# A change to a kernel

A Trainium2 kernel in Tile. Each change is traced through the code before it is run; then its result is given, and at the end why.

## The inputs

From the reference program:

~~~python
D_MODEL = 1024
BATCH = 1
SEQ = 512
DEPTH = 1
EPS = 1e-6
POOL_WINDOWS = (2, 4, 8, 16)
POOL_GROUPS = 4
POOL_WIDTH = D_MODEL // 2
POOL_GROUP_DIM = POOL_WIDTH // POOL_GROUPS
DN_HEADS = 8
DN_HEAD_DIM = 128
DN_WIDTH = DN_HEADS * DN_HEAD_DIM
CONV_WIDTH = 4
CHUNK = 64
PEER_HEADS = 8
N_KEYS = 128
N_EXPERTS = N_KEYS * N_KEYS
PEER_TOPK = 16
PEER_HALF = 128
PEER_QUERY_DIM = 2 * PEER_HALF
PEER_BLOCK = 64
SPLIT_POINTS = (
    POOL_WIDTH,
    POOL_WIDTH + 3 * DN_WIDTH,
    POOL_WIDTH + 4 * DN_WIDTH,
    POOL_WIDTH + 4 * DN_WIDTH + DN_HEADS,
    POOL_WIDTH + 4 * DN_WIDTH + 2 * DN_HEADS,
    POOL_WIDTH + 4 * DN_WIDTH + 2 * DN_HEADS + D_MODEL,
)
IN_COLS = POOL_WIDTH + 4 * DN_WIDTH + 2 * DN_HEADS + 2 * D_MODEL
HEAD_DIM = 64
NSA_HEADS = 8
NSA_KV_HEADS = 2
SWA_HEADS = 8
SWA_KV_HEADS = 2
CMP_BLOCK = 32
CMP_STRIDE = 16
CMP_HIDDEN = 256
SLC_BLOCK = 64
N_SELECT = 16
NSA_WINDOW = 512
SWA_WINDOW = 128
Q_BLOCK = 128
RMS_EPS = 1e-6
NEG = -1e30
def setup_inputs(seed=0):
    out = dict(first_inputs(seed))
    for name, value in second_inputs(seed + 1).items():
        if name != "x":
            out[name + "_2"] = value
    return out
def setup_inputs(seed=0):
    import zlib
    import numpy as np
    out = dict(_drawn_inputs(seed))
    spreads = {}
    factors = {'b_ada_2': 4.03, 'g_post_2': 2.67, 'pe_cmp_k_2': 64.0, 'pe_cmp_v_2': 8.0}
    for name, (base, spread) in spreads.items():
        noise = np.random.default_rng([zlib.crc32(name.encode()), seed]).standard_normal(out[name].shape)
        drawn = base * np.exp(spread * noise) if base else spread * noise
        out[name] = __import__('jax').numpy.asarray(drawn.astype(out[name].dtype))
    for name, factor in factors.items():
        out[name] = (out[name] * factor).astype(out[name].dtype)
    return out
~~~

## The kernel

This version passes the check below. Parts that the changes do not touch are left out, as marked.

~~~python
from contextlib import ExitStack
import numpy as np
import concourse.bass as bass
import concourse.tile as tile
from concourse import mybir
from concourse._compat import with_exitstack
F32 = mybir.dt.float32
F16 = mybir.dt.float16
BF16 = mybir.dt.bfloat16
I32 = mybir.dt.int32
U32 = mybir.dt.uint32
AF = mybir.ActivationFunctionType
ALU = mybir.AluOpType
AX = mybir.AxisListType
PSUM = bass.MemoryType.PSUM
DRAM = bass.MemoryType.DRAM
P = 128
S = 512
D = 1024
KD = 8
NH = 8
# ... lines 22 to 24 left out
PAIRS = [(a, b) for a in range(16) for b in range(16) if (a + 1) * (b + 1) <= 16]
GSC = 16384.0
NPAIR = len(PAIRS)
FIRST = [16, 24, 29, 33, 36, 38, 40, 42, 43, 44, 45, 46, 47, 48, 49, 1000]
PAIR_ROWS = [(0, 1, 16), (1, 1, 8), (2, 1, 5), (3, 1, 4), (4, 1, 3), (5, 3, 2), (8, 8, 1)]
PC = {}
# ... lines 31 to 51 left out
def shape_constants():
    p = np.arange(P)
    c1 = np.zeros((P, NC1), np.float32)
    def put(c, t, name, v):
        o, w = t[name]
        v = np.asarray(v, np.float32)
        c[: v.shape[0], o:o + w] = v.reshape(v.shape[0], w)
# ... lines 59 to 63 left out
    for l in range(7):
        b = 1 << l
        i, j = p[:, None] // b, p[None, :] // b
        lv.append((i % 2 == 1) & (j == i - 1))
# ... lines 68 to 84 left out
    for name, v in (("slope", slopes), ("nslope", -slopes), ("islope", 1 / slopes)):
        put(c2, C2, name, np.broadcast_to(v[None], (P, 8)))
    put(c2, C2, "qs", 0.125 / slopes[np.arange(4)[None] + 4 * (p[:, None] // 64)])
    step = np.append(np.diff([0] + FIRST)[:15], 0)
    c3 = np.concatenate([np.repeat(v, 8) for v in (np.array(FIRST), step, np.arange(16))] + [np.repeat(np.arange(P), 2)])
    return c1, c2, np.broadcast_to(c3[None], (P, c3.size)).astype(np.float16)
# ... lines 91 to 98 stand in the diff
GS, GJ, GT = (0,) * 8 + (1, 1, 1, 1), 200, (0, 0)
K0 = 6.0
URGENT = {"d1": (0, 0), "d": (50, 50), "u": (50, 50)}
TK = (1.5, 1.1, 1.0, 0.8)
@with_exitstack
def tile_model(ctx: ExitStack, tc: tile.TileContext, A, out, dbg=None, stop=None):
# ... lines 105 to 109 left out
    V, G, T = nc.vector, nc.gpsimd, nc.tensor
    side = [V]
    act = nc.scalar.activation
    cp = ctx.enter_context(tc.tile_pool(name="consts", bufs=1))
    res = ctx.enter_context(tc.tile_pool(name="resid", bufs=1))
    xp = ctx.enter_context(tc.tile_pool(name="xparts", bufs=1))
    smp = ctx.enter_context(tc.tile_pool(name="small", bufs=2))
    wp = ctx.enter_context(tc.tile_pool(name="wstream", bufs=1))
    banks = {}
    def psum_pools(stack, **sizes):
        banks.clear()
        for name, bufs in sizes.items():
            banks[name] = stack.enter_context(tc.tile_pool(name="ps" + name, bufs=bufs, space=PSUM))
    ps1 = ExitStack()
    psum_pools(ps1, pm=3, pa=4, pt=1)
    drp = ctx.enter_context(tc.tile_pool(name="dram", bufs=1, space=DRAM))
    phase = ExitStack()
    pools = {}
    def slab(name, shape=(P, 512), dt=F32):
        if pools["s"] is None:
            return pools["x"].tile([P, D], F32, tag="ring", name=name, bufs=RING)[:, :512]
        return pools["s"].tile(list(shape), dt, tag="slab", name=name)
    def ptile(name, shape, dt=F32):
        return pools["p"].tile(list(shape), dt, tag="p", name=name)
    def pm(name="pm", shape=(P, 512)):
        return banks["pm"].tile(list(shape), F32, tag="pm", name=name)
    def pa(name="pa", shape=(P, 512)):
        return banks["pa"].tile(list(shape), F32, tag="pa", name=name)
    hT = res.tile([P, KD, S], F32, name="hT")
    for i in range(4):
        nc.sync.dma_start(hT[:, 2 * i:2 * i + 2, :], A["xT"][:, 2 * i:2 * i + 2, :])
    pc = cp.tile([P, NPC], F32, name="pc")
    nc.scalar.dma_start(pc, A["pc"])
    c1 = cp.tile([P, NC1], F32, name="c1")
    nc.sync.dma_start(c1, A["c1"])
    c3 = cp.tile([P, 5 * P], F16, name="c3")
# ... lines 146 to 165 left out
    def pow2(ss, n, nm):
        sb = ss.bitcast(BF16)
        q = "pt" if "pt" in banks else "pm"
        ps = banks[q].tile([P, 1], F32, tag=q, name="ps_ss")
        for u in range(n):
            T.matmul(ps, ones_b, sb[:, 2 * u + 1:2 * u + 2], start=(u == 0), stop=(u == n - 1))
        mi = smp.tile([P, 1], I32, tag="mi", name="mi", bufs=4)
        V.tensor_scalar(mi, ps.bitcast(I32), 1, 0x7F800000, op0=ALU.logical_shift_right, op1=ALU.bitwise_and)
        sc = smp.tile([P, 2], I32, tag="sc" + nm, name="sc" + nm, bufs=(6 if nm == "w" else 1))
        V.tensor_scalar(sc[:, 0:1], mi, -1.0, float(204 << 23), op0=ALU.mult, op1=ALU.add)
        side[0].tensor_scalar(sc[:, 1:2], mi, 1.0, float(50 << 23), op0=ALU.mult, op1=ALU.add)
        f = sc.bitcast(F32)
        return f[:, 0:1], f[:, 1:2]
    seq, place = [], {}
    def plan(key, src, n, kind, group=None, usplit=False):
        place[key] = len(seq)
        seq.append(dict(key=key, src=src, n=n, kind=kind, group=group or key, usplit=usplit))
    plan("ab", A["w_ab"], 320, "split")
    for u in range(26):
        plan(("in", u), A["w_in"][u], 2048, "split")
        if u >= 14:
            plan(("ada", u - 14), A["w_ada"][u - 14], 2048, "raw")
    for u in range(2):
        plan(("pool_up", u), A["w_pool_up"][u], 2048, "split", group="pool_up")
    for u in range(4):
        plan(("dn_up", u), A["w_dn_up"][u], 2048, "split")
# ... lines 192 to 231 stand in the diff
        plan(("in2", u), A["w_in2"][u], 2048, "split")
    for src in range(2):
        plan(("in2", 2 + src), A["w_in2"][2 + src], 2048, "split")
    for u in range(4, 15):
        plan(("in2", u), A["w_in2"][u], 2048, "split")
    for u in range(2):
        plan(("nsa", u), A["w_o_nsa"][u], 2048, "split")
    for u in range(15, 19):
        plan(("in2", u), A["w_in2"][u], 2048, "split")
    for u in range(2):
        plan(("swa", u), A["w_o_swa"][u], 2048, "split")
    for u in range(4):
        plan(("out", u), A["w_out"][u], 2048, "split")
    members = {}
    for e in seq:
# ... lines 247 to 253 stand in the diff
            e = seq[at["load"]]
            e["raw"] = wp.tile([P, 2048], F32, tag="raw", name="raw", bufs=4)
            nc.sync.dma_start(e["raw"][:, :e["n"]], e["src"])
            at["load"] += 1
        if loads:
            return
        def stat():
            e = seq[at["stat"]]
            at["stat"] += 1
            if e["kind"] == "raw":
                return
            m = members[e["group"]]
            j = m.index(e)
            if j == 0:
                gstat[e["group"]] = smp.tile([P, 4], F32, tag="ss", name="ss", bufs=4)
            junk = wp.tile([P, 2048], BF16, tag="junk", name="junk", bufs=1)
            ss = gstat[e["group"]]
            act(junk[:, :e["n"]], e["raw"][:, :e["n"]], AF.Square, accum_out=ss[:, j:j + 1])
            if j == len(m) - 1:
                s, inv = pow2(ss, len(m), "w")
                for x in m:
                    x["s"], x["inv"] = s, inv
        def split_unit():
            e = seq[at["split"]]
            if e["kind"] != "raw":
                n = e["n"]
# ... lines 280 to 286 stand in the diff
                e["sp"] = sp
            at["split"] += 1
        def ahead(k):
            key = seq[at[k]]["key"]
            name = "d1" if key[0] == "d" and (key[1] < R1 or key[1] // 2 in order[1:2]) else key[0]
            p = URGENT.get(name, (0, 0))[k == "split"]
            return tc.high_priority(p) if p else ExitStack()
        while at["stat"] <= min(i + STAT, len(seq) - 1):
# ... lines 295 to 301 stand in the diff
    def need(key):
        i = place[key]
        advance(i)
        e = seq[i]
        assert e["kind"] == "raw" or "sp" in e, key
        return e
    def raw(key):
        e = need(key)
        return e["raw"][:, :e["n"]]
    def descale(e, isx, k=1.0):
        d = smp.tile([P, 1], F32, tag="dsc", name="dsc", bufs=6)
        side[0].tensor_scalar(d, e["inv"], isx, k, op0=ALU.mult, op1=ALU.mult)
        return d
    def mm3(ps, wh, wl, xh, xl, start, stop):
        T.matmul(ps, wh, xh, start=start, stop=False)
        T.matmul(ps, wh, xl, start=False, stop=False)
        T.matmul(ps, wl, xh, start=False, stop=stop)
    def proj3(ps, e, o, x):
        w = e["sp"].rearrange("p a (c k m) -> p a c k m", c=2, k=KD)
        for k in range(KD):
            mm3(ps, w[:, 0, o, k], w[:, 1, o, k], x[k][0], x[k][1], k == 0, k == KD - 1)
    def norm_add(nm, x, w=None, eng=V):
        n = x.shape[-1]
        sq = slab("sq")[:, :n]
        act(sq, x, AF.Square, scale=1.0 if w is None else w)
        if "acc" in nm:
            eng.tensor_tensor(nm["acc"], nm["acc"], sq, op=ALU.add)
        else:
            nm["acc"] = sq
    def norm_cols(nm):
        nt = nm["acc"].shape[-1] // P
        ps = pa("ps_n", (P, 4))
# ... lines 334 to 336 left out
    def rstd_cols(v):
        r = smp.tile([P, 4], F32, tag="rstd", name="rstd", bufs=6)[:, 0:v.shape[-1]]
        act(r, v, AF.Sqrt, bias=epsc, scale=1.0 / D)
        V.reciprocal(r, r)
        return r
    def cols_bcast(r):
        nt = r.shape[-1]
        ps = pa("ps_nb")
        for i in range(nt):
            T.matmul(ps[:, i * P:i * P + P], r[:, i:i + 1].to_broadcast([P, P]), ident, start=True, stop=True)
        return ps[:, 0:nt * P]
    def weight_bound(wcol, n, nm):
        jk = smp.tile([P, 16], F32, tag="wbj", name="wbj", bufs=1)
        ss = smp.tile([P, 4], F32, tag="wbs", name="wbs", bufs=1)
        V.scalar_tensor_tensor(jk[:, :n], wcol, 1.0, wcol, op0=ALU.mult, op1=ALU.mult, accum_out=ss[:, 0:1])
        return pow2(ss, 1, nm)
    def norm3_scale(wname, nm):
        w = pcol(wname)
        s, inv = weight_bound(w, 8, nm)
        sx = cp.tile([P, 3], F32, name="sx" + nm)
        V.tensor_scalar(sx[:, 0:1], s, 1.0 / 32.0, None, op0=ALU.mult)
        V.tensor_scalar(sx[:, 1:2], inv, 32.0, None, op0=ALU.mult)
        ws = cp.tile([P, 8], F32, name="ws" + nm)
        V.tensor_scalar(ws, w, sx[:, 0:1], None, op0=ALU.mult)
        return ws, sx[:, 1:2], (s, inv)
    def norm3(nm, sl, ws, each=None, pool=False):
        r = cols_bcast(rstd_cols(norm_cols(nm)))
        for k in range(KD):
# ... lines 365 to 384 left out
    pools["s"] = phase.enter_context(tc.tile_pool(name="slab1", bufs=22))
    pools["q"] = phase.enter_context(tc.tile_pool(name="q8", bufs=6))
# ... lines 387 to 391 left out
    ws, isx, _ = norm3_scale("mix_norm_w", "m")
    norm3(nrm, slice(0, S), ws, pool=True)
# ... lines 394 to 396 left out
        ps = pm("ps_in")
# ... lines 398 to 405 left out
    ps = pm("ps_ab")
# ... lines 407 to 420 left out
    def delta_gen(half, q4, k4, v4_):
        h0 = half * 4
        st = None
        yield
        for n in range(NCH):
# ... lines 426 to 429 left out
            cb = lambda t: t[:, n, h0:h0 + 4, None].to_broadcast([P, 4, P])
# ... lines 431 to 435 left out
            for r in range(4):
                g1 = gcol[:, n, h0 + r:h0 + r + 1]
# ... lines 438 to 451 left out
            L = d2
# ... lines 453 to 477 left out
            for l in range(1, 7):
                lm = slab("lm")
                G.tensor_tensor(v4(lm), v4(L), lb(l), op=ALU.mult)
                px = pa("ps_x")
# ... lines 482 to 520 left out
            if n < NCH - 1:
# ... lines 522 to 524 left out
                s2 = slab("st")
# ... lines 526 to 531 left out
                st = s2
# ... lines 533 to 544 left out
        V.scalar_tensor_tensor(ab_[r8], xa_[r8], 0.0, ab_[r8], op0=ALU.max, op1=ALU.add)
# ... lines 546 to 564 left out
        V.tensor_tensor(becol, ecol_g, bcol, op=ALU.mult)
# ... lines 566 to 606 left out
    for _ in range(GJ):
# ... lines 608 to 611 left out
    nc.scalar.dma_start(crow, bass.AP(tensor=A["c"].tensor, offset=A["c"].offset, ap=[[0, P], [1, D]]))
# ... lines 613 to 621 left out
        ps, dsc = in_tile(24 + g)
        steps(1, GT[0])
        t = slab("xa")
        act(t, ps, AF.Copy, scale=dsc)
# ... lines 626 to 631 left out
    def pool_sum(g):
# ... lines 633 to 635 left out
        while sh < win_:
            s2 = slab("psum")
# ... lines 638 to 648 left out
        ps = pa("ps_pool")
        T.matmul(ps, pwt[:, g, :], pds[g], start=True, stop=True)
        o = pds[g]
        act(o, ps, AF.Copy, scale=pcol("pool_scale")[:, g:g + 1])
# ... lines 653 to 656 left out
        act(hi, v, AF.Copy, scale=s)
        V.scalar_tensor_tensor(lo, v, s, hi, op0=ALU.mult, op1=ALU.subtract)
    for h in range(NH):
        ps, dsc = in_tile(28 + h)
# ... lines 661 to 683 left out
        ps = pa("ps_rb")
# ... lines 685 to 689 left out
        G.tensor_tensor(z, z, o, op=ALU.mult)
# ... lines 691 to 694 left out
        ps, dsc = in_tile(36 + j)
# ... lines 696 to 701 left out
        act(t, ps, AF.Sigmoid, scale=dsc)
# ... lines 703 to 747 left out
        V.tensor_scalar(c[:, 1:2], e["inv"], inv, 2.0 ** 16, op0=ALU.mult, op1=ALU.mult)
# ... lines 749 to 751 left out
    for u in range(2):
# ... lines 753 to 756 left out
        for c in range(4):
# ... lines 758 to 760 left out
            dt_ = u * 4 + c
            V.scalar_tensor_tensor(gates[dt_], ps, dsc, gates[dt_], op0=ALU.mult, op1=ALU.mult)
    merged = []
    for u in range(4):
# ... lines 765 to 769 left out
        for c in range(2):
            dt_ = u * 2 + c
# ... lines 772 to 778 left out
            merged.append((t[:, 0], t[:, 1]))
    dump("merged", gates[11])
    ws2, isx2, (s_w, inv_w) = norm3_scale("ffn_norm_w", "f")
    nrm = [{}, {}]
    dscs = {}
    def mix(u, c, sl):
        e = need(("mix", u))
        if u not in dscs:
            dscs[u] = descale(e, rg[:, 1:2])
        o = xs[u * 2 + c][:, sl]
        ps = pm("ps_mo")[:, :sl.stop - sl.start]
        proj3(ps, e, c, [(a[:, sl], b[:, sl]) for a, b in merged])
        V.scalar_tensor_tensor(o, ps, dscs[u], o, op0=ALU.mult, op1=ALU.add)
        for i, h in enumerate((HA, HB)):
# ... lines 793 to 797 left out
    for u in range(2):
        for c in range(2):
            mix(u, c, slice(0, S))
# ... lines 801 to 812 left out
    px = phase.enter_context(tc.tile_pool(name="px", bufs=1))
    pools["x"] = px
    side[0] = G
    stage1 = ExitStack()
    s1 = stage1.enter_context(tc.tile_pool(name="stage1", bufs=1))
    pools["s"] = stage1.enter_context(tc.tile_pool(name="slab2", bufs=14))
    keys = raw("keys").rearrange("p (j m) -> p j m", j=16)
    xrow = px.tile([P, D], F32, tag="row", name="xrow")
    for i in range(2):
        act(xrow[:, i * 512:i * 512 + 512], xps[i], AF.Copy, scale=isx2)
    xnd = [(a[:, P:], b[:, P:]) for a, b in xn]
    vi = s1.tile([P, 2048], F32, name="vi")
    val = vi[:, 0:1024].rearrange("p (t f h k) -> p t f h k", t=4, f=2, h=NH)
    idx = vi.bitcast(U32)[:, 1024:2048].rearrange("p (t f h k) -> p t f h k", t=4, f=2, h=NH)
    def top16(items):
        for v, w, bv, bi in items:
            V.max(bv[:, 0:8], v)
        for v, w, bv, bi in items:
            V.max_index(bi[:, 0:8], bv[:, 0:8], v)
        for v, w, bv, bi in items:
            V.match_replace(w, bv[:, 0:8], v, -3.0e38)
        for v, w, bv, bi in items:
            V.max(bv[:, 8:16], w)
        for v, w, bv, bi in items:
            V.max_index(bi[:, 8:16], bv[:, 8:16], w)
    wk = cp.tile([P, 2], F32, name="wk")
    V.tensor_scalar(wk[:, 0:1], s_w, 2.0 ** -37, None, op0=ALU.mult)
    V.tensor_scalar(wk[:, 1:2], inv_w, 2.0 ** 23, None, op0=ALU.mult)
# ... lines 841 to 886 stand in the diff
        if s < P:
            V.scalar_tensor_tensor(r, r, 1.0, xrow, op0=ALU.mult, op1=ALU.mult, accum_out=rowu[:, s:s + 1])
            if s == P - 1:
                act(rowu, rowu, AF.Gelu)
                V.tensor_tensor(rowg, rowg, rowu, op=ALU.mult)
            return
        s -= P
        g = rowg[:, s:s + 1]
        if not ysum:
            y = pools["2"].tile([P, D], F32, tag="ysum", name="ysum", bufs=1)
            V.tensor_scalar(y, r, g, None, op0=ALU.mult)
# ... lines 898 to 912 stand in the diff
    def rows_done():
        tick(1000)
        y = ysum[0]
        for i in range(2):
            ps = pa("ps_yt")
            for j in range(4):
# ... lines 919 to 988 stand in the diff
        nc.scalar.copy(i2T[:, sl], ps[:, 2 * P:3 * P])
        act(ghT[:, sl], ps[:, 0:P], AF.Copy, scale=GSC)
        V.scalar_tensor_tensor(glT[:, sl], ps[:, 0:P], GSC, ghT[:, sl], op0=ALU.mult, op1=ALU.subtract)
    def gate_chunk(ch):
        stg = [s1.tile([P, 64, 32], F32, tag="stg", name="stg", bufs=3) for _ in range(2)]
        for o8 in range(4):
            t0 = ch * 32 + o8 * 8
            B, Ah, Al = (slab(n_, (P, 4, P, 2), F16) for n_ in ("ohB", "ohA", "ohL"))
            im = iota_m[:, None].to_broadcast([P, 4, P, 2])
            col = lambda t: t[:, t0:t0 + 8].rearrange("p (q e) -> p q e", e=2)[:, :, None, :].to_broadcast([P, 4, P, 2])
            V.tensor_tensor(Ah, im, col(i1T), op=ALU.is_equal)
            V.tensor_tensor(B, im, col(i2T), op=ALU.is_equal)
            V.tensor_tensor(Al, Ah, col(glT), op=ALU.mult)
            A2 = slab("ohH", (P, 4, P, 2), F16)
# ... lines 1003 to 1016 left out
    for j in range(16):
        if j % 2 == 0:
            early(QD[j // 2])
        h, f = divmod(j, 2)
        e = need(("q", j // 2))
        if j < 2:
            if j == 0:
                qps = [pm("ps_q"), pm("ps_q")]
                for sl in (HA, HB):
                    for c in range(2):
                        proj3(qps[c][:, sl], e, c, [(a[:, sl], b[:, sl]) for a, b in xn])
            ps = qps[j]
        else:
            ps = pm("ps_q")
            proj3(ps, e, j % 2, xn)
        if "dsc" not in e:
            e["dsc"] = descale(e, isx2)
        qT = slab("pq")
        act(qT, ps, AF.Copy, scale=e["dsc"])
        ps = pa("ps_sc")
        for tt in range(4):
            T.matmul(ps[:, tt * P:(tt + 1) * P], qT[:, tt * P:(tt + 1) * P], keys[:, j, :], start=True, stop=True)
        sc, sc2 = slab("sc"), slab("sc2")
# ... lines 1040 to 1045 stand in the diff
        gelu[g] = t
    def load_gates(g, q=nc.sync):
        gt = pools["2"].tile([P, TD // 32, 4, 32], F32, tag="gt", name="gt", bufs=2)
        hf, o = divmod(g * 4, 64)
# ... lines 1050 to 1058 stand in the diff
            hi, lo = (v.rearrange("p i (c t) -> p c i t", t=32) for v in (ct[:, 0], ct[:, 1].bitcast(BF16)))
            V.scalar_tensor_tensor(t, gt, ca[:, 0:1], t, op0=ALU.mult, op1=ALU.mult)
# ... lines 1061 to 1083 stand in the diff
                norm_add(nm[2], x, pcol("final_norm_w")[:, dt_:dt_ + 1], eng=G)
            elif piece is None:
                tick(TK[1] if 2 * q >= R1 else TK[2])
    for op in PLAN.split():
        if op == "D":
# ... lines 1089 to 1124 stand in the diff
        t = smp.tile([P, 4], F32, tag="r1b", name="r1b", bufs=2)[:, :n // P]
        V.tensor_tensor(t, r1, r1, op=ALU.mult)
        V.tensor_tensor(t, t, pB, op=ALU.mult)
        r2 = rstd_cols(t)
        V.tensor_tensor(r2, r2, r1, op=ALU.mult)
        t = cols_bcast(r2)
        for k in range(KD):
            v = slab("nv")[:, :n]
            V.scalar_tensor_tensor(v, xs[k][:, sl], gss[:, k:k + 1], t, op0=ALU.mult, op1=ALU.mult)
            act(xn[k][0][:, sl], v, AF.Identity, bias=gss[:, 8 + k:9 + k])
            V.scalar_tensor_tensor(xn[k][1][:, sl], v, gss[:, 8 + k:9 + k], xn[k][0][:, sl],
# ... lines 1136 to 1142 stand in the diff
    lp = phase.enter_context(tc.tile_pool(name="late", bufs=1))
    c2 = lp.tile([P, NC2], F32, name="c2")
    nc.scalar.dma_start(c2, A["c2"])
    def k2(name):
        o, w = C2[name]
        return c2[:, o:o + w]
    def p2(ct):
        e = need(("in2", ct // 2))
        if ct < 2:
            ps = p01[ct]
        else:
            ps = pm("ps_in2")
            proj3(ps, e, ct % 2, xn)
        if "dsc" not in e:
            e["dsc"] = descale(e, ish2)
        return ps, e["dsc"]
    def tproj(ct, nm, f=AF.Copy, k=None):
        ps, dsc = p2(ct)
        if k is not None:
            d = smp.tile([P, 1], F32, tag="dq", name="dq", bufs=2)
# ... lines 1163 to 1165 left out
        act(t, ps, f, scale=dsc)
        return t
    wn = [need(("nat", u)) for u in range(2)]
    ndsc = descale(wn[0], ish2)
    vnat, gnsa = [], []
    def first(sl):
        e = need(("in2", 0))
        for c in range(2):
            proj3(p01[c][:, sl], e, c, [(a[:, sl], b[:, sl]) for a, b in xn])
    for tt in range(4):
        ps = pm("ps_nat")
        for k in range(KD):
            w = wn[k // 4]["sp"][:, :, :4 * 408].rearrange("p a (k m) -> p a k m", k=4)[:, :, k % 4, :]
            sl = slice(tt * P, (tt + 1) * P)
# ... lines 1180 to 1182 left out
            T.matmul(ps[:, 0:408], xl, w[:, 0], start=False, stop=(k == KD - 1))
        t = slab("vnat")
        act(t[:, 0:384], ps[:, 0:384], AF.Copy, scale=ndsc)
        act(t[:, 384:408], ps[:, 384:408], AF.Sigmoid, scale=ndsc)
        vnat.append(t)
        if tt == 2:
            p01 = [pa("ps_in2") for _ in range(2)]
            first(slice(0, 384))
    first(slice(384, 512))
    w1s = {}
    for src in range(2):
        for u in range(2):
            for i in range(4):
                t = slab("cmpw")
                nc.sync.dma_start(t, A["w_cmp1"][src, u][:, i * 512:i * 512 + 512])
# ... lines 1198 to 1200 left out
    nc.scalar.dma_start(wc2, A["w_cmp2"])
# ... lines 1202 to 1204 left out
    for src in range(2):
        ps, dsc = p2(src)
        pk = lp.tile([P, 2, S], F32, tag="pack", name="pack", bufs=2)
        for g in range(2):
            gs = slice(g * 64, g * 64 + 64)
# ... lines 1210 to 1218 left out
    psum_pools(ps2, pm=2, pa=3, pp=2, po=1)
# ... lines 1220 to 1252 left out
    def cmp_probs(qt):
        qsl = slice(qt * P, qt * P + P)
        pg = [pa("ps_c"), pa("ps_c")]
        for r in range(4):
            for g in range(2):
                gs = slice(g * 64, g * 64 + 64)
# ... lines 1259 to 1261 left out
        for g in range(2):
            g4 = lambda t: t.rearrange("p (r c) -> p r c", r=4)
            V.tensor_tensor(g4(s_[:, g * 124:g * 124 + 124]), g4(pg[g][:, 0:124]),
                            cmp_dist[:, qt, None, :].to_broadcast([P, 4, 31]), op=ALU.add)
        s3 = s_[:, 0:248].rearrange("p (h c) -> p h c", h=NH)
# ... lines 1267 to 1269 left out
        V.tensor_tensor(s3, s3, bc(mx), op=ALU.subtract)
# ... lines 1271 to 1277 left out
        V.tensor_tensor(s3, s3, bc(l_), op=ALU.mult)
# ... lines 1279 to 1294 left out
    def scores_a(j, qt):
        nk = (qt + 1) * P
# ... lines 1297 to 1320 left out
    def values_a(j, qt, po):
        nk = (qt + 1) * P
        mx, ss = state.pop((j, qt))
        nm = smp.tile([P, 2, 2], F32, tag="nma", name="nma", bufs=2)
        l_ = smp.tile([P, 2, 2], F32, tag="la", name="la", bufs=2)
        V.tensor_tensor(nm, mx, nsl[:, None, HP(j)].to_broadcast([P, 2, 2]), op=ALU.mult)
        for br in range(2):
            for e in range(2):
                act(ss[br, e][:, :nk], ss[br, e][:, :nk], AF.Exp, bias=nm[:, br, e:e + 1],
                    scale=2.0 ** -(j + 4 * e + 1), accum_out=l_[:, br, e:e + 1])
        V.reciprocal(l_, l_)
        gates_ = vnat[qt][:, 392:408].rearrange("p (b h) -> p b h", b=2)[:, :, HP(j)]
        V.tensor_tensor(l_, l_, gates_, op=ALU.mult)
# ... lines 1334 to 1355 left out
    def scores_b(j):
        mx = smp.tile([P, 4, 2], F32, tag="mxb", name="mxb", bufs=2)
        ss = {}
        for q2 in range(2):
            pss = [pa("ps_s"), pa("ps_s")]
            for qt in (q2 * 2, q2 * 2 + 1):
                kt0 = max(qt - 1, 0)
                nk = (qt + 1 - kt0) * P
# ... lines 1364 to 1367 left out
            for e in range(2):
                ss[q2, e] = s_ = slab("s")
                for qt in (q2 * 2, q2 * 2 + 1):
                    nk = P if qt == 0 else 256
                    c = qt % 2 * 256
                    V.tensor_tensor_reduce(out=s_[:, c:c + nk], in0=pss[e][:, c:c + nk], in1=k2("dist_swa")[:, -nk:],
                                           scale=1.0, scalar=-3.0e38, op0=ALU.add, op1=ALU.max,
                                           accum_out=mx[:, qt, e:e + 1])
        state[j, "b"] = (mx, ss)
    def values_b(j, po):
        mx, ss = state.pop((j, "b"))
        b4 = lambda t: t[:, None, HP(j)].to_broadcast([P, 4, 2])
        nm = smp.tile([P, 4, 2], F32, tag="nmb", name="nmb", bufs=2)
        l_ = smp.tile([P, 4, 2], F32, tag="lb", name="lb", bufs=2)
        es = smp.tile([P, 4, 2], F32, tag="esb", name="esb", bufs=2)
        V.tensor_tensor(mx, mx, b4(sinks), op=ALU.max)
        V.tensor_tensor(nm, mx, b4(nsl), op=ALU.mult)
        for qt in range(4):
            for e in range(2):
                nk = P if qt == 0 else 256
# ... lines 1388 to 1392 left out
        V.tensor_tensor(l_, l_, es, op=ALU.add)
        V.reciprocal(l_, l_)
        for q2 in range(2):
# ... lines 1396 to 1398 left out
            for e in range(2):
                for qt in (q2 * 2, q2 * 2 + 1):
                    nk = P if qt == 0 else 256
# ... lines 1402 to 1414 left out
        V.tensor_scalar(d, dsc, 0.5, None, op0=ALU.mult)
# ... lines 1416 to 1418 left out
        ps, dsc = p2(zc + 2 * j + ab)
        d = half(dsc)
        t = slab("zt")
        act(t, ps, AF.Tanh, scale=d)
        V.scalar_tensor_tensor(t, t, 1.0, ps, op0=ALU.add, op1=ALU.mult)
# ... lines 1424 to 1427 left out
        V.scalar_tensor_tensor(t, t, d, po, op0=ALU.mult, op1=ALU.mult)
# ... lines 1429 to 1432 left out
        ps, dsc = p2(21 + i)
        t = slab("mgate")
        act(t, ps, AF.Tanh, scale=half(dsc))
# ... lines 1436 to 1442 left out
    pos = {}
    for i, (j, x) in enumerate(units):
        if i + 1 < len(units):
            scores(units[i + 1])
        if x in (0, "b"):
            pos[j] = po = banks["po"].tile([P, 512], F32, tag="po", name="ps_o")
# ... lines 1449 to 1465 left out
    for i in range(2):
        s_, inv = pow2(o_ss[i], 4, f"o{i}")
# ... lines 1468 to 1479 left out
    for ab, nm in enumerate(("nsa", "swa")):
        for u in range(2):
# ... lines 1482 to 1492 left out
            for c in range(4):
# ... lines 1494 to 1496 left out
                dt_ = u * 4 + c
# ... lines 1498 to 1515 left out
        ps = pm("ps_out")[:, :sl.stop - sl.start]
# ... lines 1517 to 1543 left out
def layout(i):
    f = lambda a: np.asarray(a)
    L = {}
# ... lines 1547 to 1562 left out
    for nm in ("a_log", "dt_bias"):
        o, _ = PC[nm]
# ... lines 1565 to 1571 left out
    xa, qkv, z, be, al, ga, gb = np.split(w, [512, 3584, 4608, 4616, 4624, 5648], axis=1)
    t = _tiles(qkv)
    order = [part * 8 + half * 4 + r for half in range(2) for part in range(3) for r in range(4)]
# ... lines 1575 to 1582 left out
    L["w_query"] = _units(_tiles(f(i["peer_w_query"])[0]), 2)
# ... lines 1584 to 1588 left out
    up = f(i["peer_up"])[0].reshape(64, 2, P, D)
# ... lines 1590 to 1602 left out
    nat = np.concatenate([kvs[:, 128:], kvw[:, 128:], kvb[:, 128:], gn], 1)
# ... lines 1604 to 1626 left out
~~~

## The check

Each version is built for the chip and then run in the instruction-level simulator with its race detector on. The run must end, and the outputs must be finite and agree with the reference within bounds. A version can fail by a data race, a semaphore race, a deadlock, NaN or inf, wrong values, a read of memory that it has not written, or a refusal by the build. The simulator fills memory that was never written with NaN and refuses most reads of bytes that still belong to an earlier tile. Tile gives a tile its slot at its first write; tiles of one tag take their slots in the order in which the code first writes them, while other ready work may be reordered; a deadlock over slots is found when the kernel is built. The race detector takes semaphore waits and drains, with what follows from them, as order. Queue order serves between TensorE's matmuls and transposes, except in the row-tile case below; on another engine it does not order a compute instruction's write after an earlier compute instruction's read, whatever the distance. It also counts as data races, when nothing orders them, two engines on one PSUM bank and 32-partition quadrant, reads included; two matmuls from different row tiles of one tiling mode into one bank and quadrant; and two Pool instructions in which different Q7 cores both read or both write the same 16 partitions, the cores being counted from each operand's start partition. A wait on an engine's compute instruction covers its earlier compute instructions. Most reads of SBUF or PSUM bytes last written under another tensor's name are refused, padding included.

## Change 1, to the kernel above

~~~diff
--- before.py
+++ after.py
@@ -91,8 +91,9 @@
 R1 = 20
 TD = 384
 RING = 4
+SPB = 3
 GB = 3
-PLAN = "s0 D s1 D g0 D g1 D g2 D g3 D s2 D g4 D g5 D g6 D g7 D s3 g8 D g9 g10 D g11"
+PLAN = "D s1 D g0 D g1 D g2 D g3 D s2 D g4 D g5 D g6 D g7 D s3 g8 D g9 g10 D g11"
 QD = (0, 1, 1, 1, 1, 1, 1, 1)
 SL3 = 40
 DEC = 17
@@ -192,40 +193,45 @@
     for u in range(4):
         plan(("mix", u), A["w_mix_out"][u], 2048, "split")
     plan("keys", A["keys"], 2048, "raw")
-    nd = 0
-    for u in range(8):
-        for g in range(nd, nd + QD[u]):
-            for v in range(2):
-                plan(("d", g, v), A["down"][g * 2 + v], 2048, "split", group=("d", g))
-        nd += QD[u]
-        plan(("q", u), A["w_query"][u], 2048, "split")
     order, fresh = [], list(range(R1 // 2, 16))
     for i in range(R1 // 2):
         order.append(i)
         while fresh and len(order) * R1 < (i + 1) * 32:
             order.append(fresh.pop(0))
-    events = [("D", g) for g in range(R1)]
-    prep = lambda q: [("D" if g >= R1 else "L", g) for g in (2 * q, 2 * q + 1)]
-    pre = {i: prep(q) for i, q in enumerate(order)}
-    for i in range(16):
-        if i == 0:
-            events += pre[0] + [("C", order[0])] + [e for e in pre[1] if e[0] == "D"]
-            if pre[1][0][0] == "L":
-                events += pre[1]
+    early_ = lambda q: 2 * q < R1
+    halves_ = lambda q: [("D", g, u) for g in (2 * q, 2 * q + 1) for u in range(2)]
+    slots = [[[] for _ in range(4)] for _ in order]
+    for i, q in enumerate(order):
+        if i > 1 and not early_(q):
+            free = [s for w in slots[i - 2:i - 1] for s in w]
+            for j, x in enumerate(halves_(q)):
+                free[j * len(free) // 4].append(x)
+    stage2 = [("L", order[0])] + ([("L", order[1])] if early_(order[1]) else halves_(order[1])) + [("C", order[0])]
+    for i, q in enumerate(order):
         if i + 1 < 16:
-            events.append(("C", order[i + 1]))
-        if i + 2 < 16 and pre[i + 2][0][0] == "L":
-            events += pre[i + 2]
-        events.append(("U", order[i]))
-        if i + 2 < 16 and pre[i + 2][0][0] == "D":
-            events += pre[i + 2]
-    for e, g in events[nd:]:
-        if e == "D":
-            for u in range(2):
-                plan(("d", g, u), A["down"][g * 2 + u], 2048, "split", group=("d", g))
-        elif e == "U":
-            for u in range(4):
-                plan(("u", g, u), A["up"][g * 4 + u], 2048, "split", usplit=g != order[15] or u < 2)
+            stage2.append(("C", order[i + 1]))
+        if i + 2 < 16 and early_(order[i + 2]):
+            stage2.append(("L", order[i + 2]))
+        for u in range(4):
+            stage2 += [("U", q, u)] + slots[i][u]
+    def plan_down(g, u):
+        plan(("d", g, u), A["down"][g * 2 + u], 2048, "split")
+    nd = 0
+    for u in range(8):
+        for g in range(nd, nd + QD[u]):
+            plan_down(g, 0)
+            plan_down(g, 1)
+        nd += QD[u]
+        plan(("q", u), A["w_query"][u], 2048, "split")
+    for g in range(nd, R1):
+        plan_down(g, 0)
+        plan_down(g, 1)
+    for x in stage2:
+        if x[0] == "D":
+            plan_down(*x[1:])
+        elif x[0] == "U":
+            q, u = x[1:]
+            plan(("u", q, u), A["up"][q * 4 + u], 2048, "split", usplit=q != order[15] or u < 2)
     for u in range(2):
         plan(("nat", u), A["w_nat"][u], 4 * 408, "split", group="nat")
     for u in range(2):
@@ -247,7 +253,7 @@
         members.setdefault(e["group"], []).append(e)
     at = {"load": 0, "stat": 0, "split": 0}
     LOAD, STAT, SPLIT = 3, 3, 1
-    gstat = {}
+    gstat, hold = {}, [place["nat", 0]]
     rq = {"t": -K0, "in": 0, "out": 0}
     def advance(i, loads=False, split=0):
         while at["load"] <= min(i + LOAD, len(seq) - 1):
@@ -280,7 +286,7 @@
                 if e["usplit"]:
                     sp = pools["2"].tile([P, 2, 2048], F16, tag="usp", name="usp", bufs=2)
                 else:
-                    sp = wp.tile([P, 2, 2048], F16, tag="sp", name="sp", bufs=3)
+                    sp = wp.tile([P, 2, 2048], F16, tag="sp", name="sp", bufs=SPB)
                 act(sp[:, 0, :n], e["raw"][:, :n], AF.Copy, scale=e["s"])
                 rq["lo"] = V.scalar_tensor_tensor(sp[:, 1, :n], e["raw"][:, :n], e["s"], sp[:, 0, :n],
                                                   op0=ALU.mult, op1=ALU.subtract)
@@ -295,7 +301,7 @@
             with ahead("stat"):
                 stat()
         while at["split"] <= min(i + (split or SPLIT), len(seq) - 1):
-            if seq[at["split"]]["kind"] != "raw" and "s" not in seq[at["split"]]:
+            if seq[at["split"]]["kind"] != "raw" and "s" not in seq[at["split"]] or at["split"] == hold[0]:
                 break
             with ahead("split"):
                 split_unit()
@@ -841,46 +847,39 @@
     first_, step_, iota_ = (c3[:, i * P:(i + 1) * P].rearrange("p (a h) -> p a h", h=NH) for i in range(3))
     ged = drp.tile([R1, P, 4 * TD], F32, name="gedram")
     rowg = px.tile([P, P], F32, name="rowg")
-    rowi = px.tile([P, P], I32, name="rowi")
+    rowi = [px.tile([P, 64], I32, name=f"rowi{i}") for i in range(2)]
     rowu = px.tile([P, P], F32, name="rowu")
     iota_m = c3[:, 3 * P:].rearrange("p (m e) -> p m e", e=2)
     selT = s1.tile([P, 4, TD], F16, name="selT")
     i1T, i2T, ghT, glT = (selT[:, i] for i in range(4))
     gd = drp.tile([TD // 32, 2, P, 64, 32], F32, name="gdram")
-    rows_on = []
+    lim = [0]
     gelu, gts, cexp, csg, yds = {}, {}, {}, {}, {}
-    last = [0]
-    def expert_down(g):
-        if g < R1:
-            t = s1.tile([P, TD // 32, 4, 32], F32, tag="gelu", name="gelu", bufs=2)
-        else:
-            t = pools["2"].tile([P, TD // 32, 4, 32], F32, tag="gelu", name="gelu", bufs=GB)
-        gs = None
-        for i in range(4):
-            e = need(("d", g, i // 2))
-            last[0] = place["d", g, i // 2]
-            if gs is None:
-                gs = descale(e, isx2)
-                cs = smp.tile([P, 2], F32, tag="cs", name="cs", bufs=R1 + 4)
-                G.tensor_scalar(cs[:, 0:1], e["s"], wk[:, 0:1], None, op0=ALU.mult)
-                G.tensor_scalar(cs[:, 1:2], e["inv"], wk[:, 1:2], None, op0=ALU.mult)
-                csg[g] = cs
+    def expert_down(g, u):
+        if u == 0:
+            pool, n = (s1, 2) if g < R1 else (pools["2"], GB)
+            gelu[g] = pool.tile([P, TD // 32, 4, 32], F32, tag="gelu", name="gelu", bufs=n)
+        t, e = gelu[g], need(("d", g, u))
+        gs = descale(e, isx2)
+        if g // 2 not in csg:
+            csg[g // 2] = smp.tile([P, 2, 4], F32, tag="cs", name="cs", bufs=R1 // 2 + 3)
+        cs, j = csg[g // 2], g % 2 * 2 + u
+        G.tensor_scalar(cs[:, 0, j:j + 1], e["s"], wk[:, 0:1], None, op0=ALU.mult)
+        G.tensor_scalar(cs[:, 1, j:j + 1], e["inv"], wk[:, 1:2], None, op0=ALU.mult)
+        for c in range(2):
             ps = pm("ps_d")
-            proj3(ps[:, :TD], e, i % 2, xnd)
-            act(t[:, :, i], ps[:, :TD].rearrange("p (c t) -> p c t", t=32), AF.Gelu, scale=gs)
-            if rows_on:
-                tick(TK[0] if g >= R1 else TK[3], 2 * P if g >= R1 else P - 1)
-        if g < R1:
-            nc.scalar.dma_start(ged[g], t.rearrange("p c i t -> p (c i t)"))
-        else:
-            gelu[g] = t
-    LAG = 3
+            proj3(ps[:, :TD], e, c, xnd)
+            act(t[:, :, 2 * u + c], ps[:, :TD].rearrange("p (c t) -> p c t", t=32), AF.Gelu, scale=gs)
+            tick(TK[0] if g >= R1 else TK[3])
+        if g < R1 and u:
+            nc.scalar.dma_start(ged[g], gelu.pop(g).rearrange("p c i t -> p (c i t)"))
+    LAG = RING - 1
     rows_, ysum = {}, []
     def fetch(s):
         r = px.tile([P, D], F32, tag="ring", name="ring", bufs=RING)
         src = A["down_rows"] if s < P else A["up_rows"]
         G.indirect_dma_start(out=r, out_offset=None, in_=src,
-                             in_offset=bass.IndirectOffsetOnAxis(ap=rowi[:, s % P:s % P + 1], axis=0))
+                             in_offset=bass.IndirectOffsetOnAxis(ap=rowi[s % P // 64][:, s % 64:s % 64 + 1], axis=0))
         rows_[s] = r
     def row_step(s):
         r = rows_.pop(s)
@@ -898,15 +897,16 @@
             ysum.append(y)
         else:
             V.scalar_tensor_tensor(ysum[0], r, g, ysum[0], op0=ALU.mult, op1=ALU.add)
-    def tick(n, most=2 * P):
-        rq["t"] = min(rq["t"] + n, most)
-        while rq["in"] < LAG:
-            fetch(rq["in"])
-            rq["in"] += 1
-        while rq["out"] < min(int(rq["t"]), 2 * P):
-            while rq["in"] <= min(rq["out"] + LAG, 2 * P - 1):
+    def tick(n):
+        if not lim[0]:
+            return
+        rq["t"] = min(rq["t"] + n, lim[0])
+        while rq["out"] < int(rq["t"]) or rq["in"] < LAG:
+            while rq["in"] <= min(rq["out"] + LAG, lim[0] - 1):
                 fetch(rq["in"])
                 rq["in"] += 1
+            if rq["out"] >= int(rq["t"]):
+                break
             with tc.issue_after(rq["ins" if "ins" in rq else "lo"].ins):
                 row_step(rq["out"])
             rq["out"] += 1
@@ -919,70 +919,73 @@
                 T.transpose(ps[:, j * P:(j + 1) * P], y[:, (i * 4 + j) * P:(i * 4 + j + 1) * P], ident)
             o = hT[:, i * 4:i * 4 + 4, 0:P]
             V.tensor_tensor(o, o, ps.rearrange("p (j m) -> p j m", j=4), op=ALU.add)
-    ev = list(events)
+    done = [0]
     def early(n=1):
         for _ in range(n):
-            if ev[0] == ("D", R1 - 1) or ev[0][1] < R1 and ev[0][0] == "D":
-                expert_down(ev.pop(0)[1])
+            expert_down(done[0], 0)
+            expert_down(done[0], 1)
+            done[0] += 1
     def over_a(o, a, b, op):
-        V.tensor_tensor(o, a, b[:, :, None, :].to_broadcast([P, 16, 16, NH]), op=op)
+        V.tensor_tensor(o, a, b[:, :, None, :].to_broadcast([P, 16, 16, b.shape[-1]]), op=op)
     def sum_a(o, t):
         n = 8
         while n:
             d = t[:, 0:n] if n > 1 else o
             V.tensor_tensor(d if n > 1 else o[:, None], t[:, 0:n], t[:, n:2 * n], op=ALU.add)
             n //= 2
-    def select(tt):
-        ih = smp.tile([P, 2, 16, NH], F16, tag="ih", name="ih", bufs=1)
-        V.tensor_copy(ih, idx[:, tt].rearrange("p f h k -> p f k h"))
-        di = smp.tile([P, 16, NH], F16, tag="di", name="di", bufs=1)
+    def select(tt, h0=0, h1=NH):
+        nh, hs = h1 - h0, slice(h0, h1)
+        nk = nh * 16
+        ih = smp.tile([P, 2, 16, nh], F16, tag="ih", name="ih", bufs=1)
+        V.tensor_copy(ih, idx[:, tt, :, hs].rearrange("p f h k -> p f k h"))
+        di = smp.tile([P, 16, nh], F16, tag="di", name="di", bufs=1)
         V.memset(di[:, 15], 0.0)
         V.tensor_tensor(di[:, 0:15], ih[:, 0, 1:16], ih[:, 0, 0:15], op=ALU.subtract)
-        cand = slab("cand")[:, :NH * NPAIR].rearrange("p (h c) -> p h c", h=NH)
+        cand = slab("cand")[:, :nh * NPAIR].rearrange("p (h c) -> p h c", h=nh)
         o = 0
         for a0, na, nb in PAIR_ROWS:
             n = na * nb
-            shp = [P, NH, na, nb]
+            shp = [P, nh, na, nb]
             V.tensor_tensor(cand[:, :, o:o + n].rearrange("p h (a b) -> p h a b", a=na),
-                            val[:, tt, 0, :, a0:a0 + na, None].to_broadcast(shp),
-                            val[:, tt, 1, :, None, 0:nb].to_broadcast(shp), op=ALU.add)
+                            val[:, tt, 0, hs, a0:a0 + na, None].to_broadcast(shp),
+                            val[:, tt, 1, hs, None, 0:nb].to_broadcast(shp), op=ALU.add)
             o += n
         tp = slab("tp")
-        top = tp[:, 0:P].rearrange("p (h k) -> p h k", h=NH)
-        ex = tp[:, P:2 * P].rearrange("p (h k) -> p h k", h=NH)
-        pos = tp.bitcast(U32)[:, 3 * P:4 * P].rearrange("p (h k) -> p h k", h=NH)
-        c2_ = slab("cand2").rearrange("p (h c) -> p h c", h=NH)
-        top16([(cand[:, h, :], c2_[:, h, :NPAIR], top[:, h], pos[:, h]) for h in range(NH)])
-        p16, st, i1, i2 = (smp.tile([P, 16, NH], F16, tag=t, name=t, bufs=1) for t in ("p16", "st", "i1", "i2"))
+        top = tp[:, 0:nk].rearrange("p (h k) -> p h k", h=nh)
+        ex = tp[:, P:P + nk].rearrange("p (h k) -> p h k", h=nh)
+        pos = tp.bitcast(U32)[:, 3 * P:3 * P + nk].rearrange("p (h k) -> p h k", h=nh)
+        c2_ = slab("cand2")[:, :nh * 64].rearrange("p (h c) -> p h c", h=nh)
+        top16([(cand[:, h, :], c2_[:, h, :NPAIR], top[:, h], pos[:, h]) for h in range(nh)])
+        p16, st, i1, i2 = (smp.tile([P, 16, nh], F16, tag=t, name=t, bufs=1) for t in ("p16", "st", "i1", "i2"))
         ge, t1, t2 = (s1.tile([P, 64, 32], F32, tag="stg", name="stg", bufs=3).rearrange("p i t -> p (i t)")
-                      .bitcast(F16)[:, 0:2048].rearrange("p (a k h) -> p a k h", a=16, k=16) for _ in range(3))
-        each = lambda t: t[:, None].to_broadcast([P, 16, 16, NH])
+                      .bitcast(F16)[:, 0:256 * nh].rearrange("p (a k h) -> p a k h", a=16, k=16) for _ in range(3))
+        each = lambda t: t[:, None].to_broadcast([P, 16, 16, nh])
         V.tensor_copy(p16, pos.rearrange("p h k -> p k h"))
-        over_a(ge, each(p16), first_, ALU.is_ge)
-        over_a(t2, ge, step_, ALU.mult)
+        over_a(ge, each(p16), first_[:, :, 0:nh], ALU.is_ge)
+        over_a(t2, ge, step_[:, :, 0:nh], ALU.mult)
         over_a(t1, ge, di, ALU.mult)
         sum_a(st, t2)
         sum_a(i1, t1)
         V.tensor_tensor(st, p16, st, op=ALU.subtract)
-        V.tensor_tensor(i1, i1, ih[:, 0, 0:1].to_broadcast([P, 16, NH]), op=ALU.add)
-        over_a(ge, each(st), iota_, ALU.is_equal)
+        V.tensor_tensor(i1, i1, ih[:, 0, 0:1].to_broadcast([P, 16, nh]), op=ALU.add)
+        over_a(ge, each(st), iota_[:, :, 0:nh], ALU.is_equal)
         over_a(t2, ge, ih[:, 1], ALU.mult)
         sum_a(i2, t2)
-        V.tensor_tensor(ex, top, top[:, :, 0:1].to_broadcast([P, NH, 16]), op=ALU.subtract)
+        V.tensor_tensor(ex, top, top[:, :, 0:1].to_broadcast([P, nh, 16]), op=ALU.subtract)
         act(ex, ex, AF.Exp)
-        sm = smp.tile([P, NH, 1], F32, tag="sm", name="sm", bufs=1)
+        sm = smp.tile([P, nh, 1], F32, tag="sm", name="sm", bufs=1)
         V.tensor_reduce(sm, ex, AX.X, ALU.add)
         V.reciprocal(sm, sm)
-        w = rowg if tt == 0 else tp[:, P:2 * P]
-        V.tensor_tensor(w.rearrange("p (h k) -> p h k", h=NH), ex, sm.to_broadcast([P, NH, 16]), op=ALU.mult)
+        w = rowg[:, h0 * 16:h1 * 16] if tt == 0 else tp[:, P:2 * P]
+        V.tensor_tensor(w.rearrange("p (h k) -> p h k", h=nh), ex, sm.to_broadcast([P, nh, 16]), op=ALU.mult)
         if tt == 0:
             V.tensor_scalar(i1, i1, float(P), None, op0=ALU.mult)
-            V.tensor_tensor(rowi.rearrange("p (h k) -> p k h", h=NH), i1, i2, op=ALU.add)
+            V.tensor_tensor(rowi[h0 // 4].rearrange("p (h k) -> p k h", h=nh), i1, i2, op=ALU.add)
             return
         sl = slice((tt - 1) * P, tt * P)
         ps = pa("ps_tr")
         for i, v in enumerate((i1, i2)):
-            V.tensor_copy(tp[:, (2 + i) * P:(3 + i) * P].rearrange("p (h k) -> p k h", h=NH), v)
+            V.tensor_copy(tp[:, (2 + i) * P:(3 + i) * P].rearrange("p (h k) -> p k h", h=nh), v)
         for i in range(3):
             T.transpose(ps[:, i * P:(i + 1) * P], tp[:, (1 + i) * P:(2 + i) * P], ident)
         nc.scalar.copy(i1T[:, sl], ps[:, P:2 * P])
@@ -1040,6 +1043,9 @@
         nc.scalar.copy(sc, ps)
         top16([(sc[:, tt * P:(tt + 1) * P], sc2[:, tt * P:(tt + 1) * P], val[:, tt, f, h], idx[:, tt, f, h])
                for tt in range(4)])
+        if j % 8 == 7:
+            select(0, j // 8 * 4, j // 8 * 4 + 4)
+            lim[0] = 64 + j // 8 * 64
     def load_gelu(g):
         t = pools["2"].tile([P, TD // 32, 4, 32], F32, tag="gelu", name="gelu", bufs=GB)
         nc.sync.dma_start(t.rearrange("p c i t -> p (c i t)"), ged[g])
@@ -1050,9 +1056,11 @@
         q.dma_start(gt.rearrange("p c i t -> p c (i t)"), gd[:, hf, :, o:o + 4, :].rearrange("c p i t -> p c (i t)"))
         gts[g] = gt
     def combine(*gs):
-        ca, cb = (csg[g] for g in gs)
-        V.tensor_tensor(ca[:, 0:1], ca[:, 0:1], cb[:, 0:1], op=ALU.min)
-        V.tensor_tensor(ca[:, 1:2], ca[:, 1:2], cb[:, 1:2], op=ALU.max)
+        cs = csg[gs[0] // 2]
+        ca = smp.tile([P, 2], F32, tag="ca", name="ca", bufs=3)
+        V.tensor_reduce(ca[:, 0:1], cs[:, 0], AX.X, ALU.min)
+        V.tensor_reduce(ca[:, 1:2], cs[:, 1], AX.X, ALU.max)
+        csg[gs[0] // 2] = ca
         for g in gs:
             t, gt = gelu.pop(g), gts.pop(g)
             ct = pools["2"].tile([P, 2, 4, TD], F16, tag="cexp", name="cexp", bufs=4)
@@ -1061,23 +1069,23 @@
             nc.scalar.copy(hi, t)
             V.tensor_tensor(lo, t, hi, op=ALU.subtract)
             cexp[g] = ct
-    def expert_up(q, piece=None, nm=None):
+    def expert_up(q, u, piece=None, nm=None):
         sl = piece or slice(0, TD)
         n = sl.stop - sl.start
-        for dt_ in range(KD):
-            e = need(("u", q, dt_ // 2))
-            if (q, dt_ // 2) not in yds:
-                yds[q, dt_ // 2] = smp.tile([P, 1], F32, tag="yd", name="yd", bufs=5)
-                G.tensor_tensor(yds[q, dt_ // 2], e["inv"], csg[2 * q][:, 1:2], op=ALU.mult)
+        e = need(("u", q, u))
+        if (q, u) not in yds:
+            yds[q, u] = smp.tile([P, 1], F32, tag="yd", name="yd", bufs=5)
+            G.tensor_tensor(yds[q, u], e["inv"], csg[q][:, 1:2], op=ALU.mult)
+        w8 = e["sp"].rearrange("p a (i m) -> p a i m", i=8)
+        for dt_ in (2 * u, 2 * u + 1):
             ps = pm("ps_u") if piece and dt_ % 2 else pa("ps_u")
-            w8 = e["sp"].rearrange("p a (i m) -> p a i m", i=8)
             for i in range(8):
                 ct = cexp[2 * q + i // 4]
                 w = w8[:, :, i, dt_ % 2 * P:(dt_ % 2 + 1) * P]
                 ch, cl = ct[:, 0, i % 4, sl], ct[:, 1, i % 4, sl].bitcast(BF16)
                 mm3(ps[:, :n], w[:, 0], w[:, 1], ch, cl, i == 0, i == 7)
             o = xs[dt_][:, P + sl.start:P + sl.stop]
-            rq["ins"] = V.scalar_tensor_tensor(o, ps[:, :n], yds[q, dt_ // 2], o, op0=ALU.mult, op1=ALU.add)
+            rq["ins"] = V.scalar_tensor_tensor(o, ps[:, :n], yds[q, u], o, op0=ALU.mult, op1=ALU.add)
             if nm is not None:
                 x = xs[dt_][:, nm[0]]
                 norm_add(nm[1], x)
@@ -1089,36 +1097,35 @@
             early()
         elif op[0] == "s":
             select(int(op[1:]))
-            if op == "s0":
-                rows_on.append(1)
         else:
             gate_chunk(int(op[1:]))
-    while ev[0][0] == "D" and ev[0][1] < R1:
-        early()
+    early(R1 - done[0])
     stage1.close()
     pools["2"] = phase.enter_context(tc.tile_pool(name="stage2", bufs=1))
     pools["s"] = None
     nU, lg = 0, [g for q in order for g in (2 * q, 2 * q + 1)]
     for g in lg[:2]:
         load_gates(g, nc.scalar)
-    for e_, g in ev:
-        if e_ == "D":
-            expert_down(g)
-        elif e_ == "L":
-            load_gelu(g)
-        elif e_ == "C":
-            combine(2 * g, 2 * g + 1)
+    lim[0] = 2 * P
+    for x in stage2:
+        if x[0] == "D":
+            expert_down(*x[1:])
+        elif x[0] == "L":
+            load_gelu(2 * x[1])
+            load_gelu(2 * x[1] + 1)
+        elif x[0] == "C":
+            combine(2 * x[1], 2 * x[1] + 1)
             nU += 2
-            for x in lg[nU:nU + 2]:
-                load_gates(x)
-        elif e_ == "U":
-            if g != order[15]:
-                expert_up(g)
+            for g in lg[nU:nU + 2]:
+                load_gates(g)
+        elif x[1] != order[15]:
+            expert_up(*x[1:])
     rows_done()
     x2s = []
     for sl, pc_ in ((slice(0, 384), slice(0, 256)), (slice(384, 512), slice(256, 384))):
         nm = (sl, {}, {})
-        expert_up(order[15], pc_, nm)
+        for u in range(4):
+            expert_up(order[15], u, pc_, nm)
         n = sl.stop - sl.start
         pA, pB = norm_cols(nm[1]), norm_cols(nm[2])
         r1 = rstd_cols(pA)
@@ -1136,7 +1143,7 @@
                                    op0=ALU.add, op1=ALU.subtract)
         x2s.append((sl, r1))
     phase.close()
-    side[0] = V
+    side[0], hold[0] = V, None
     if stop == "peer":
         return
     pools["s"] = phase.enter_context(tc.tile_pool(name="slab3", bufs=SL3))
~~~

### Trace

1. The hunks, in order.
- Constants: adds `SPB = 3`; drops `s0` from `PLAN`.
- Planning: builds `slots` and `stage2`; down units become single groups; late `D` halves interleave between `U` units.
- `hold = [place["nat", 0]]` is added.
- The `sp` tag takes `bufs=SPB`.
- The split loop also breaks at `hold[0]`.
- `rowi` becomes two `[P, 64]` tiles; `lim`; `expert_down(g, u)`; `cs` becomes `[P, 2, 4]` per pair, 13 bufs; `LAG = RING - 1`; `fetch` indexes `rowi`.
- `tick` is bounded by `lim[0]`.
- `early` counts with `done`; `select` takes a head range (tags `ih`, `di`, `p16`, `stg`, slabs).
- The q loop calls `select(0, ...)` at j = 7 and 15.
- `combine` reduces into the new tag `ca`.
- `expert_up(q, u)` does two `dt_` per call.
- The stage-2 driver runs `stage2`; the tail runs four units for each of two pieces.
- `hold[0]` is cleared after `phase.close()`.

2. The schedule, by hand. With `R1 = 20`, `fresh` is 10..15 and the fill rule is `len*20 < (i+1)*32`. That gives order = 0,10,1,11,2,3,12,4,13,5,14,6,7,15,8,9. Late pairs (q ≥ 10) sit at i = 1,3,6,8,10,13. For i > 1, `free` is the four lists of `slots[i-2]`, and half j goes to `free[j]`. So pair 11 goes into slots[1], 12 into slots[4], 13 into slots[6], 14 into slots[8], 15 into slots[11]. `C order[i+1]` is emitted at the top of trip i, so pair 11 (i = 3) is combined at trip 2, after its halves in trip 1. Every late pair is down before its combine. Pair 10 is done in the prologue.

3. Early-down count. `QD` sums to 7 and `PLAN` holds 11 `D`, so `early(R1 - done[0])` is `early(2)`. The calls follow the plan order g = 0..19.

4. Does the `gelu` tag in stage 2 (`GB = 3`) deadlock? Prologue writes g0, g1 (L0), g20, then g21, the fourth tile. It needs g0 released by `combine(0, 1)`, written later in code. `combine` needs `csg[0]`, `gts` 0 and 1 and fresh `cexp` slots. None of these depends on pair 10, so the scheduler can run it first. The old prologue placed C0 before these D events, so this waiting is new. Tile may reorder ready work, and no `issue_after` edge runs into `combine`. The row steps follow `rq["lo"]`, a split, and do not feed `combine`. The wait resolves. Next, C10 frees g20 and g21, and L1 takes two slots. In trip 0, slots[0] is empty. Trip 1 starts with C1, freeing both before g22, g23. Trip 3: C2, L3. Trip 4: C3, then D12. Trip 5: C12, L4. At most one pair is live after the prologue, so 3 suffices.

5. `cexp` (4 bufs): C0 and C10 fill four. C1 opens trip 1 after U0 finished in trip 0. Two pairs live, which fits.

6. `cs` (13 bufs): pairs 0..9 hold ten tiles, pair 10 the eleventh. Each frees at its combine. All four columns j = `g%2*2+u` are written in rows 0 and 1 before the reduce reads `cs[:, 0]` and `cs[:, 1]`. `g // 2 not in csg` holds only once per pair, and combine comes after all four halves. Min over four `s` and max over four `inv` extend the old two-way min and max, and each half descales with its own `gs`. The scales stay consistent.

7. `ca` (3 bufs): ca of order[i] is read by `yds` in trip i; ca of order[i+1] is made at that trip's top. Two live. In the tail, `yds` for pair 9 are four of 5 bufs, all live across both pieces, and earlier ones are released.

8. Split slots in stage 2. The sequence alternates U (tag `usp`, 2 bufs) and D (tag `sp`, 3 bufs), with `SPLIT = 1`. Each unit is consumed once before the split two ahead, so neither tag overfills. Was any `usp` split traced before `pools["2"]` exists? The last early unit (d,19,1) splits ahead to (d,20,0), which is `sp`. No missing pool.

9. The tail. Units u = 0,1 of pair 9 use `usp`, u = 2,3 use `sp`, all live over both pieces. `usp` holds two of two once pair 8's units release. `sp` holds two of three. `need(("u", 9, 3))` would split nat 0; `hold` stops it. After clearing, `need(("nat", 0))` splits nat 0 if its `s` is set: stat runs to i+3, covering nat 1. `raw` (4 bufs): at i = (u,9,3) loads run to nat0, nat1, in2 0, three unsplit plus the unit itself, which splits and frees. Afterwards nat0, nat1, in2 0 take the three `sp` slots, and in2 1's split is traced only at `need(("in2", 0))`, inside the tt loop. Its slot frees when nat 0's last matmuls end at tt = 3, which do not need in2 1. This part is unchanged in shape and closes on that.

10. Does `fetch` read `rowi` before it is written? `lim[0]` is 0 until j = 7, and `tick` returns. At j = 7 heads 0..3 (j = 2h+f, up to 7) have both halves in `val`/`idx`; `select(0, 0, 4)` writes `rowi[0]` (4×16 = 64 columns) and `rowg[:, 0:64]`. Fetches are capped at `lim-1 = 63`, all in `rowi[0]`. At j = 15, `rowi[1]` and `rowg[:, 64:128]` are written and lim is 128. For s ≥ P, `s % P // 64` and `s % 64` give the same column as before. Each read follows its write.

11. `tick` termination. First call: t = −5.2, `in` = 0 < 3; the inner loop fetches 0..3, then `out >= int(t)` breaks. Four ring tiles in four bufs. At `out` = 63 with lim 64, `in` stops at 64 and row 63 is present. With t capped, `out` reaches 64 and the loop ends. When lim rises, step 64 first fetches 64..67. `rq["lo"]` exists from earlier splits.

12. Row steps with s ≥ P allocate `ysum` from `pools["2"]`. In stage 1 lim ≤ 128, so `out` ≤ 128 and only s ≤ 127 run; `lim[0] = 2 * P` is set after the pool exists. Step 127 applies Gelu to `rowu` and multiplies `rowg`, both fully written by then. Stage-1 ticks number 16×4 = 64 from j = 8 on, ×0.8 ≈ 51, so `out` stays near 45. The rest drains in stage 2 and `tick(1000)`; `xrow` lives in `px`, still open.

13. Ring sharing. With `pools["s"] = None` the tail slabs use tag `ring`, after `rows_done` consumed all rows. No conflict.

14. Half-width select. `first_`, `step_`, `iota_` repeat each value over h, so slicing `0:nh` is exact. `c2_` width 64 per head covers NPAIR = 16+8+5+4+3+6+8 = 50. `top` 0:64, `ex` 128:192, `pos` 384:448 are disjoint. `ge` uses 1024 fp16 = 16×16×4. Broadcasts use `b.shape[-1]`. Tags size to the maximum. `ih` reads `idx[:, 0, :, 0:4]` only, already written. `keys` holds one `raw` slot through the q loop as before; select now holds at most three more slabs of 14 and frees them.

15. Row steps now start inside the q loop, each ordered after a split by `issue_after`. A fetch waits on a row step, which waits on the latest split, which waits on an `sp` slot freed by matmuls whose descale runs on GpSimd as independent ready work. The scheduler places it; no cycle forms.

16. Weighing. Space growth is small (`ca`, `cs` from 24 to 13 tiles). No race, unwritten read or shape fault was found. The riskiest point is the fourth `gelu` tile in the prologue, closed because `combine(0, 1)` depends on nothing from pair 10; next is the early `rowi[1]` read, closed by `min(rq["out"] + LAG, lim[0] - 1)`. The forecast is a pass, with a slot deadlock the main residual risk.

Verdict before the run: it passes the check (chance of passing: 66 in 100).

### Result

The version passed the check.

## Why change 1 passed

A near version deadlocked:

~~~text
DeadlockException: Deadlock detected!
Tile rowi_5483 (needed by I-7744, InstTensorTensor from kernel.py::983) is waiting for a slot of tag 'rowi' (without tag= or offset=, a tile's tag is its name) of pool 'px' (bufs=1); all of that tag's slots are held by rowi_5482.
Tile i1_7966 (needed by I-7982, InstTensorTensor from kernel.py::934) is waiting for a slot of tag 'i1' (without tag= or offset=, a tile's tag is its name) of pool 'small' (bufs=1); all of that tag's slots are held by i1_7712.
[cut]
~~~

From that version to this one:

~~~diff
--- before.py
+++ after.py
@@ -848,5 +848,5 @@
     ged = drp.tile([R1, P, 4 * TD], F32, name="gedram")
     rowg = px.tile([P, P], F32, name="rowg")
-    rowi = [px.tile([P, 64], I32, name="rowi") for _ in range(2)]
+    rowi = [px.tile([P, 64], I32, name=f"rowi{i}") for i in range(2)]
     rowu = px.tile([P, P], F32, name="rowu")
     iota_m = c3[:, 3 * P:].rearrange("p (m e) -> p m e", e=2)
~~~

The change moves selection of token tile 0 into the q loop and runs it in two halves, while the row gathers start between them. That makes `rowi` the fragile place. `select(0, 0, 4)` writes `rowi[0]` at j = 7 and `select(0, 4, 8)` writes `rowi[1]` at j = 15. `fetch` reads `rowi[s % P // 64]`, so `rowi[0]` serves s = 0..63 for `down_rows` and again s = 128..191 for `up_rows`. Both tiles must be live together.

The line `name=f"rowi{i}"` makes this possible. The message states the rule: without `tag=` or `offset=`, a tile's tag is its name, and pool `px` has `bufs=1`. Two names give two tags, with one slot each.

The near version named both tiles `"rowi"`. Its message shows rowi_5483 waiting for the one slot, held by rowi_5482. That slot frees only after fetch 191. Tiles of tag `ring` are first written in code order, so that fetch waits behind fetches 64..127, which read the unwritten second tile. The second message line likely follows from the first: the stalled write reads `i1`, so i1_7712 never releases and i1_7966 finds no slot.

Tile found the cycle while building, so that version gave no program.

On a chip. No chip run of this version is shown, and a pass in the simulator leaves that open.

The trace in hindsight. The forecast was right, but the trace never tested the tag of the two `rowi` tiles. Step 10 checked write before read, but did not conclude from the reads at s = 128..191 that `rowi[0]` is still live when `rowi[1]` is written. Steps 4, 10 and 12 carried the forecast.

Step 2 is false from the ninth entry of `order`: at i = 4 the test 160 < 160 fails, so `order` is 0,10,1,11,2,3,12,4,5,13,6,14,7,8,15,9. The late pairs sit at i = 1,3,6,9,11,14, and pairs 13, 14 and 15 go into `slots[7]`, `slots[9]` and `slots[12]`. Each is still down before its combine. Step 9 carries the error on: the `usp` units before pair 9 belong to pair 15, not pair 8. Step 3 is false: `PLAN` holds 13 `D`, so with the 7 of `QD` the last call is `early(0)`. Step 12 is false in "16×4 = 64": only 3 groups (j = 2, 4, 6) run before `lim[0]` is set, so 17 remain and `expert_down` gives 68 ticks, t ≈ 48. Its conclusion stands, because `lim[0]` is at most 128 in stage 1.

Step 9 rested on left-out lines, and step 15 on scheduler behaviour. The pass settles both for the build.

To carry over. When a change splits one tile into several that stay live together, check that each has its own name or tag, or enough `bufs`, because in a `bufs=1` pool the name of a tile without `tag=` or `offset=` is its tag, and tiles of one name share one slot. Find the last read of the first tile and compare it with the first write of the second.
